# A change to a kernel

A Trainium2 kernel in raw Bass. Each change is traced through the code before it is run; then its result is given, and at the end why.

## The inputs

From the reference program:

~~~python
D_MODEL = 1024
BATCH = 1
SEQ = 256
DEPTH = 2
CHUNK = 64
N_A_LAYERS = DEPTH // 2
N_B_LAYERS = DEPTH - N_A_LAYERS
GMLP_BLOCK = 128
GMLP_WIDTH = D_MODEL
GMLP_GROUPS = 8
GMLP_GROUP_DIM = GMLP_WIDTH // GMLP_GROUPS
N_HEADS = 16
HEAD_DIM = D_MODEL // N_HEADS
LEFT_CHUNKS = 8
BAND = (LEFT_CHUNKS + 1) * CHUNK
PAD = LEFT_CHUNKS * CHUNK
REL_CLIP = 128
REL_SIZE = 2 * REL_CLIP + 1
D_FF = ((8 * D_MODEL // 3 + 127) // 128) * 128
CONV_WIDTH = 3
EPS = 1e-6
NEG_INF = -1e30
PLE_DIM = 256
SB_HEADS = 8
SB_HEAD_DIM = 64
SB_WIDTH = SB_HEADS * SB_HEAD_DIM
RW_HEADS = 8
RW_HEAD_DIM = 64
RW_WIDTH = RW_HEADS * RW_HEAD_DIM
RW_DECAY_LORA = 64
RW_AAA_LORA = 64
RW_GATE_LORA = 160
RW_GN_EPS = 64e-5
RW_IN = 3 * RW_WIDTH + RW_DECAY_LORA + RW_AAA_LORA + RW_GATE_LORA
HYB_IN = 3 * SB_WIDTH + RW_IN
HYB_OUT = SB_WIDTH + RW_WIDTH
MLA_HEADS = 16
MLA_NOPE = 64
MLA_ROPE = 32
MLA_V = 64
MLA_Q_RANK = 384
MLA_KV_RANK = 256
MLA_DOWN = MLA_Q_RANK + MLA_KV_RANK + MLA_ROPE
def setup_inputs(seed=0):
    out = dict(first_inputs(seed))
    for name, value in second_inputs(seed + 1).items():
        if name != "x":
            out[name + "_2"] = value
    return out
def setup_inputs(seed=0):
    import zlib
    import numpy as np
    out = dict(_drawn_inputs(seed))
    spreads = {}
    factors = {'a_v_norm_g': 5.007,
     'a_b_s': 7.592,
     'kv_norm_g': 8.0,
     'b_norm_g': 8.0,
     'f_conv_b': 5.26,
     'ffn_conv_b_2': 8.0,
     'ple_gate_norm_2': 5.866,
     'rw_a0_2': 4.227,
     'rw_k_k_2': 2.999,
     'rw_ln_w_2': 3.168,
     'rw_ln_b_2': 8.0,
     'mla_q_norm_2': 8.0,
     'mla_kv_norm_2': 5.198}
    for name, (base, spread) in spreads.items():
        noise = np.random.default_rng([zlib.crc32(name.encode()), seed]).standard_normal(out[name].shape)
        drawn = base * np.exp(spread * noise) if base else spread * noise
        out[name] = __import__('jax').numpy.asarray(drawn.astype(out[name].dtype))
    for name, factor in factors.items():
        out[name] = (out[name] * factor).astype(out[name].dtype)
    return out
~~~

## The kernel

This version passes the check below. Parts that the changes do not touch are left out, as marked.

~~~python
from contextlib import ExitStack
import numpy as np
import concourse.bass as bass
from concourse import mybir
F32 = mybir.dt.float32
F32R = mybir.dt.float32r
I32 = mybir.dt.int32
ALU = mybir.AluOpType
ACT = mybir.ActivationFunctionType
AX_X = mybir.AxisListType.X
P = 128
T = 256
D = 1024
KD = D // P
FF = 2816
KF = FF // P
PAIRS = KF // 2
CHUNK = 16 * P
RING = 4
# ... lines 20 to 24 left out
HEADS = 16
# ... lines 26 to 31 left out
_PLAN = [("gm_v", 4), ("gm_u", 4), ("gm_o", 4), ("up0", 22), ("dn0", 11),
         ("at_k", 4), ("at_v", 4), ("at_q", 4), ("at_o", 4), ("up1", 22), ("dn1", 11),
         ("hy", 14), ("hy_o", 4), ("up2", 22), ("dn2", 11), ("pl_p0", 1), ("pl_g0", 4),
         ("ml_d", 3), ("ml_q", 3), ("ml_k", 2), ("ml_v", 1), ("ml_o", 4),
         ("up3", 22), ("dn3", 11), ("pl_p1", 1), ("pl_g1", 4)]
C0, NCH = {}, 0
for _name, _n in _PLAN:
    C0[_name] = NCH
# ... lines 40 to 52 left out
OUT_GM, OUT_GATED, OUT_FF0, OUT_KV, OUT_Q, OUT_FF1, OUT_HY, OUT_FF2, OUT_PL0, OUT_FF3, OUT_PL1 = range(11)
N_GM, N_FF0, N_AT, N_FF1, N_FIN1, N_HY, N_FF2, N_PL0, N_ML, N_FF3, N_PL1, N_FIN2 = range(12)
EARLY = {N_FF0: ("f_norm0", 2), N_AT: ("kv_norm", 3), N_FF1: ("f_norm1", 2), N_HY: ("at_norm0", 3),
         N_FF2: ("ff_norm0", 2), N_ML: ("at_norm1", 3), N_FF3: ("ff_norm1", 2)}
EARLY_AT = {n: i for i, n in enumerate(EARLY)}
SCALED_AT = {n: sum(c for m, (_, c) in EARLY.items() if m < n) for n in EARLY}
FINAL_XT = 8 * 11
# ... lines 60 to 65 stand in the diff
    with ExitStack() as ctx:
        def sem(name):
            return ctx.enter_context(nc.semaphore(name))
        def sb(name, shape, dt=F32, where=ctx):
            return where.enter_context(nc.sbuf_tensor(name, shape, dt))
        raw = [sb(f"raw{i}", [P, CHUNK]) for i in range(RING)]
# ... lines 72 to 77 left out
        xB = sb("xB", [P, KD, 2, T], F32R)
        with ExitStack() as ph:
            xt = sb("xt", [P, KD, T], where=ph)
            xA = sb("xA", [P, KD, 2, T], F32R, ph)
# ... lines 82 to 95 left out
            with ExitStack() as f:
# ... lines 97 to 99 left out
                at_bias = sb("at_bias", [P, HEADS, T], where=f)
                at_pr = [sb(f"at_pr{i}", [P, 384], where=f) for i in range(3)]
                at_pt = [sb(f"at_pt{i}", [P, 384], where=f) for i in range(2)]
                at_st = sb("at_st", [P, 3, 2 * HEADS], where=f)
            with ExitStack() as f:
                ml_q = sb("ml_q", [P, HEADS, T], where=f)
                ml_k = sb("ml_k", [P, HEADS, T], where=f)
# ... lines 107 to 110 left out
                ml_st = sb("ml_st", [P, 3, 2 * HEADS], where=f)
                ml_con = sb("ml_con", [P, 384], where=f)
                ml_cs = sb("ml_cs", [P, T], where=f)
                ml_pos = sb("ml_pos", [P, T], I32, f)
                ml_kr = sb("ml_kr", [P, T], where=f)
            ml_bias, ml_fold = ml_con[:, 0:256], ml_con[:, 256:384]
            ml_rs = [t[:, 0:T] for t in ml_pt]
            ml_ang, ml_n = ml_pr[0][:, 0:T], ml_pr[1][:, 0:T]
# ... lines 119 to 141 left out
        ps = ctx.enter_context(nc.psum_tensor("ps", [P, 8, 512], F32))
        eye, ones = eye_ones[:, 0:P], eye_ones[:, P:2 * P]
        def half(bank, h):
            return ps[:, bank, T * h:T * h + T]
# ... lines 146 to 172 left out
        raw_scaled = sem("raw_scaled")
# ... lines 174 to 207 left out
        ml_landed, cs_arg, cs_made, c_evac, kr_made, c_ss, c_rs, c_made, c_hi, c_lo = [
            sem(n) for n in ("ml_landed", "cs_arg", "cs_made", "c_evac", "kr_made", "c_ss", "c_rs", "c_made", "c_hi",
                             "c_lo")]
        up_done, ml_evac, ml_rope, fold_done, kr_spread = [
            sem(n) for n in ("up_done", "ml_evac", "ml_rope", "fold_done", "kr_spread")]
# ... lines 213 to 226 left out
        def early_tile(n):
            return xB if n in (N_HY, N_ML) else xA
# ... lines 229 to 239 left out
        class Chunk:
            def __init__(self, first, it=None):
                self.first, self.it, self.slot = first, it, first % RING
            def count(self, more):
                return self.first + more if self.it is None else self.it * RING + (self.first + more)
            def landed(self):
                n = 16 * (self.first // RING + 1)
                return n if self.it is None else self.it * 16 + n
            def ahead(self):
                if self.it is None and self.first + AHEAD >= NCH:
                    return None
                return Chunk(self.first + AHEAD, self.it)
# ... lines 252 to 258 left out
        def _(sp):
# ... lines 260 to 266 left out
            with sp.Fori(1, NCH // RING) as it:
                for s in range(RING):
                    sp.wait_ge(lo_made, it * RING + (s + 1 - RING))
                    src = stream[bass.ds(it * RING + s, 1)].rearrange("a p n -> p (a n)")
                    sp.dma_start(raw[s][:], src).then_inc(raw_landed[s], 16)
# ... lines 272 to 274 left out
            for b in range(4):
                sp.wait_ge(xt_made, FINAL_XT + 2 * b + 2)
                sp.dma_start(out[:, 2 * b:2 * b + 2], xt[:, 2 * b:2 * b + 2]).then_inc(stored, 16)
            sp.wait_ge(stored, 64)
        @block.gpsimd
        def _(pool):
            def add_squares(n):
                pool.wait_ge(sq_made, 4 * n + 2)
                nc.gpsimd.tensor_tensor(xt[:, 0:2, :], xt[:, 0:2, :], xt[:, 2:4, :], ALU.add).then_inc(sq_added, 1)
# ... lines 284 to 304 left out
            add_squares(N_FF2)
# ... lines 306 to 308 left out
            add_squares(N_ML)
# ... lines 310 to 318 left out
        def _(act):
            own = Own(act, act_own)
            def split_hi(c):
                if c is None:
                    return
                act.wait_ge(raw_landed[c.slot], c.landed())
                at_least(act, chunk_used, c.count(1 - RING))
                nc.scalar.activation(w_hi[c.slot][:], raw[c.slot][:], ACT.Copy).then_inc(hi_made, 1)
            def inverse_root(dst, sums, width, made):
                own.mark(nc.scalar.activation(dst, sums, ACT.Ln, bias=col("eps"), scale=1.0 / width))
                own.wait()
                nc.scalar.activation(dst, dst, ACT.Exp, scale=-0.5).then_inc(made, 1)
            def square(n, b, preload=True):
                if n == 0:
                    act.wait_ge(x_landed[b], 16)
                else:
                    act.wait_ge(h_updated, 4 * (n - 1) + b + 1)
                if b == 2 and preload:
                    nc.scalar.preload_act_table_set("natural_log_exp_and_others")
                if n in EARLY:
                    for k in (2 * b, 2 * b + 1):
                        last = nc.scalar.activation(early_tile(n)[:, k, 0, :], hT[:, k, :], ACT.Copy,
                                                    scale=col(EARLY[n][0], k))
                    last.then_inc(raw_hi, 1)
                nc.scalar.activation(xt[:, 2 * b:2 * b + 2, :], hT[:, 2 * b:2 * b + 2, :],
                                     ACT.Square).then_inc(sq_made, 1)
            def square_norm(n):
                for b in range(4):
                    square(n, b)
                root_norm(n)
            def root_norm(n):
                act.wait_ge(ss_summed, n + 1)
                inverse_root(rs[:], half(4, 0), D, rs_made)
            def round_x(o, dst, ahead=()):
                for u, (lo, hi) in enumerate(UNITS):
                    act.wait_ge(xt_made, 8 * o + hi)
                    nc.scalar.activation(dst[:, lo:hi, 0, :], xt[:, lo:hi, :], ACT.Copy).then_inc(x_hi_made, 1)
# ... lines 356 to 365 stand in the diff
                root_norm(n)
            def ffn(f, n):
                c0, base, both = C0[f"up{f}"], PAIRS * f, f < 2
                goff = KF if both else 0
                def linear(acc, bank, q, off):
                    for b in range(2):
                        j = 2 * q + b if isinstance(q, int) else q * 2 + b
                        last = nc.scalar.activation(acc[:, b, :], half(bank, b), ACT.Identity,
# ... lines 374 to 380 left out
                def round_hid(q, par):
                    act.wait_ge(prod_made, q + (base + 1))
                    nc.scalar.activation(rows(hid, q * 2, 2, 0), up_acc[par][:], ACT.Copy).then_inc(hid_hi, 1)
                def pair(q, par, cu, cg, first=False, second=False):
                    split_hi(cu.ahead())
                    if not first:
                        gate(q - 1, 1 - par)
                    if both:
                        act.wait_ge(chunk_used, cu.count(1))
                        if first:
                            act.wait_ge(raw_scaled, SCALED_AT[n] + 1)
                        if not (first or second):
                            act.wait_ge(hid_lo, q + (base - 1))
                        linear(up_acc[par], 2 * par, q, 0).then_inc(up_lin, 1)
                    split_hi(cg.ahead())
                    if not first:
                        round_hid(q - 1, 1 - par)
                    act.wait_ge(chunk_used, cg.count(1))
                    if first:
                        act.wait_ge(raw_scaled, SCALED_AT[n] + 2)
                    if not (first or second):
                        act.wait_ge(prod_made, q + (base - 1))
                    linear(gate_acc[par], 2 * par + 1, q, goff).then_inc(gate_lin, 1)
                pair(0, 0, Chunk(c0), Chunk(c0 + 1), first=True)
                pair(1, 1, Chunk(c0 + 2), Chunk(c0 + 3), second=True)
                pair(2, 0, Chunk(c0 + 4), Chunk(c0 + 5))
                with act.Fori(0, (PAIRS - 3) // 2) as it:
                    for j in range(2):
                        pair(it * 2 + (3 + j), (3 + j) % 2, Chunk(c0 + 6 + 2 * j, it), Chunk(c0 + 7 + 2 * j, it))
                gate(PAIRS - 1, (PAIRS - 1) % 2)
                round_hid(PAIRS - 1, (PAIRS - 1) % 2)
                d0 = C0[f"dn{f}"]
                with act.Fori(0, 2) as it:
                    for s in range(RING):
                        split_hi(Chunk(d0 + s, it).ahead())
                if f >= 2:
                    act.wait_ge(p_landed, 16 * (f - 1))
                    nc.scalar.activation(pl_x[:, :, 0, :], pl_in[:], ACT.Copy).then_inc(p_hi, 1)
                for s in range(8, PAIRS):
                    split_hi(Chunk(d0 + s).ahead())
            def attention(a, pr, pt, st):
                h0, m0 = HEADS * a, KD * a
                def exponent(h):
                    act.wait_ge(max_made, h0 + h + 1)
                    for t, (lo, hi) in enumerate(((0, P), (P, 384))):
# ... lines 426 to 429 left out
                def copy_turned(h):
# ... lines 431 to 433 left out
                    nc.scalar.activation(pt[h % 2][:], ps[:, 2 + h % 2, 0:384], ACT.Copy).then_inc(turned_copied, 1)
                def round_o(m):
                    act.wait_ge(mixed, h0 + 2 * m + 2)
                    nc.scalar.activation(xB[:, m, 0, :], half(4 + m % 4, 0), ACT.Copy).then_inc(o_hi, 1)
                for i in range(HEADS + 4):
                    if i < HEADS:
                        exponent(i)
                    if 2 <= i <= HEADS + 1:
# ... lines 442 to 444 left out
            split_hi(Chunk(0))
            for b in range(4):
                square(N_GM, b)
# ... lines 448 to 473 left out
            for g in range(12):
                if g >= early:
                    split_hi(Chunk(C0["at_k"] + g).ahead())
                else:
                    act.wait_ge(raw_scaled, SCALED_AT[N_AT] + g + 1)
                act.wait_ge(chunk_used, C0["at_k"] + g + 1)
# ... lines 480 to 496 left out
            c0 = C0["hy"]
# ... lines 498 to 510 left out
            def round_sb(u):
                act.wait_ge(sb_mixed, u + 1)
                nc.scalar.activation(xB[:, u, 0, :], half(3, u % 2), ACT.Copy).then_inc(sb_hi, 1)
# ... lines 514 to 518 left out
            for g in range(14):
# ... lines 520 to 526 left out
                elif g == 4:
                    act.wait_ge(kk_made, 1)
                    nc.scalar.activation(slot[9][:], slot[8][:], ACT.Square).then_inc(kk_sq, 1)
                elif g == 6:
# ... lines 531 to 535 left out
                    for b in range(RBLK):
                        last = nc.scalar.activation(slot[4][:, b, :], half(4 + b // 2, b % 2), ACT.Sigmoid,
                                                    bias=col("rw_a0", b))
                    last.then_inc(a_sig, 1)
                    nc.scalar.preload_act_table_set("natural_log_exp_and_others")
# ... lines 541 to 544 left out
                elif g == 7:
# ... lines 546 to 548 left out
                elif g == 9:
                    act.wait_ge(factors, 1)
                    decay(5, 0, 1.0)
                act.wait_ge(chunk_used, c0 + g + 1)
                if g < EARLY[N_HY][1]:
                    act.wait_ge(raw_scaled, SCALED_AT[N_HY] + g + 1)
                two = ps[:, hy_bank(g), :].rearrange("p (b t) -> p b t", b=2)
                if g < 8:
                    for b in range(2 if g < 7 else 1):
                        last = nc.scalar.activation(mixed_block(2 * g + b), half(hy_bank(g), b), ACT.Copy,
                                                    scale=om_mu[:, 2 * g + b:2 * g + b + 1])
                    last.then_inc(hy_lin, 1)
                elif g < 10:
                    nc.scalar.activation(sb_q[:, 2 * g - 16:2 * g - 14, :], two, ACT.Copy, scale=0.125).then_inc(hy_evac, 1)
                elif g < 12:
                    nc.scalar.activation(sb_k[:, 2 * g - 20:2 * g - 18, :], two, ACT.Copy).then_inc(hy_evac, 1)
                else:
                    nc.scalar.activation(sb_v[:, :, T * (g - 12):T * (g - 11)], two, ACT.Copy).then_inc(hy_evac, 1)
            def copy_product(i, dst):
                for b in range(2):
                    act.wait_ge(mat_done, 2 * i + b + 1)
                    nc.scalar.activation(slot[dst][:, 2 * b:2 * b + 2, :],
                                         ps[:, product_bank(i, b), :].rearrange("p (b t) -> p b t", b=2),
                                         ACT.Copy).then_inc(mat[i], 1)
# ... lines 573 to 588 left out
            split_hi(Chunk(C0["hy_o"]).ahead())
# ... lines 590 to 592 left out
            for b in range(2):
                nc.scalar.activation(slot[12][:, 2 * b:2 * b + 2, :],
                                     ps[:, 4 + b, :].rearrange("p (b t) -> p b t", b=2), ACT.Copy).then_inc(y_made, 1)
# ... lines 596 to 601 left out
                own.mark(nc.scalar.activation(slot[14][:, 2 * b:2 * b + 2, :],
                                              ps[:, b, :].rearrange("p (b t) -> p b t", b=2), ACT.Ln,
                                              bias=col("gn_eps")))
                own.wait()
                nc.scalar.activation(slot[14][:, 2 * b:2 * b + 2, :], slot[14][:, 2 * b:2 * b + 2, :], ACT.Exp,
                                     scale=-0.5).then_inc(y_rstd, 1)
            for b in range(2):
# ... lines 609 to 615 stand in the diff
                n, o = (N_PL0, OUT_PL0) if i == 0 else (N_PL1, OUT_PL1)
                c0 = C0[f"pl_p{i}"]
                square_norm(n)
                round_x(o, xA)
                split_hi(Chunk(c0).ahead())
                for b in range(4):
                    if b < 3:
                        act.wait_ge(e_done, 3 * i + b + 1)
                    else:
                        act.wait_ge(chunk_used, c0 + 1)
# ... lines 626 to 628 left out
                inverse_root(pl_rb[:], half(5, 1), D, e_rs)
                for g in range(4):
                    c = Chunk(c0 + 1 + g)
                    if g < 3:
                        split_hi(c.ahead())
# ... lines 634 to 636 left out
                    nc.scalar.activation(pl_sg[g % 2][:], ps[:, GATE_BANK[g], :].rearrange("p (b t) -> p b t", b=2),
                                         ACT.Sigmoid).then_inc(g_on, 1)
                    if g == 3:
                        nc.scalar.preload_act_table_set("natural_log_exp_and_others")
                    for b in ((), (0,), (1,), (2, 3))[g]:
                        square(n + 1, b, preload=False)
# ... lines 643 to 671 stand in the diff
                    ins = nc.scalar.activation(ml_q[0:64, 2 * g:2 * g + 2, :], two[0:64], ACT.Copy, scale=-MLA_SCALE)
                elif g < 16:
                    ins = nc.scalar.activation(ml_k[0:64, 2 * (g - 8):2 * (g - 8) + 2, :], two[0:64], ACT.Copy)
                else:
# ... lines 676 to 681 stand in the diff
            ffn(3, N_FF3)
            ple(1)
        @block.vector
        def _(dve):
            own = Own(dve, dve_own)
            def link(ins):
                own.mark(ins)
                own.wait()
            def split_lo(c):
                if c is None:
                    return
                dve.wait_ge(hi_made, c.count(1))
                nc.vector.tensor_tensor(w_lo[c.slot][:], raw[c.slot][:], w_hi[c.slot][:].bitcast(F32),
                                        ALU.subtract).then_inc(lo_made, 1)
            def only_split(name, n):
                for j in range(n):
                    split_lo(Chunk(C0[name] + j).ahead())
            def root(n):
                dve.wait_ge(rs_made, n + 1)
            def refine(y, sums, width, tmp):
                link(nc.vector.tensor_tensor(tmp, y, y, ALU.mult))
                link(nc.vector.scalar_tensor_tensor(out=tmp, in0=sums, scalar=EPS * width, in1=tmp, op0=ALU.add, op1=ALU.mult))
                link(nc.vector.tensor_scalar(tmp, tmp, -0.5 / width, 1.5, ALU.mult, ALU.add))
                link(nc.vector.tensor_tensor(y, y, tmp, ALU.mult))
            def rest_x(o, dst, u):
                lo, hi = UNITS[u]
                dve.wait_ge(x_hi_made, 5 * o + u + 1)
                nc.vector.tensor_tensor(dst[:, lo:hi, 1, :], xt[:, lo:hi, :], dst[:, lo:hi, 0, :].bitcast(F32),
                                        ALU.subtract).then_inc(x_lo_made, 1)
            rest_after = {2: 0, 3: 1, 5: 2, 7: 3}
            def scale_x(o, dst, gain, ahead=()):
                for k in range(KD):
                    nc.vector.scalar_tensor_tensor(out=xt[:, k, :], in0=hT[:, k, :], scalar=col(gain, k), in1=rs[:],
# ... lines 715 to 718 left out
                for c in ahead:
                    split_lo(Chunk(c))
            def rest_early(n, b):
                dve.wait_ge(raw_hi, 4 * EARLY_AT[n] + b + 1)
                for k in (2 * b, 2 * b + 1):
                    last = nc.vector.scalar_tensor_tensor(out=early_tile(n)[:, k, 1, :], in0=hT[:, k, :],
                                                          scalar=col(EARLY[n][0], k),
                                                          in1=early_tile(n)[:, k, 0, :].bitcast(F32), op0=ALU.mult,
                                                          op1=ALU.subtract)
                last.then_inc(raw_lo, 1)
            def scale_early(n, i, c, bank):
                dve.wait_ge(chunk_used, c + 1)
                two = ps[:, bank, :].rearrange("p (b t) -> p b t", b=2)
                nc.vector.tensor_tensor(two, two, rs[:].unsqueeze(1).broadcast_to([P, 2, T]),
                                        ALU.mult).then_inc(raw_scaled, 1)
            def add_quarter(b, bank):
# ... lines 735 to 743 stand in the diff
                    if g:
                        rest_early(n, g - 1)
                rest_early(n, 3)
            def ffn(f, n):
                c0, base, both = C0[f"up{f}"], PAIRS * f, f < 2
                goff = KF if both else 0
# ... lines 750 to 752 left out
                def convolve(acc, bank, q, off, nth):
                    for b in range(2):
                        j = q * 2 + b
                        nc.vector.scalar_tensor_tensor(out=acc[:, b, 2:T], in0=half(bank, b)[:, 0:T - 2],
                                                       scalar=dcol(f"cw{f}", j, off), in1=acc[:, b, 2:T],
                                                       op0=ALU.mult, op1=ALU.add).then_inc(tap_done, 1)
                    for b in range(2):
                        j = q * 2 + b
                        dve.wait_ge(tap_done, q * taps + (tap0 + nth + b + 1))
                        last = nc.vector.scalar_tensor_tensor(out=acc[:, b, 1:T], in0=half(bank, b)[:, 0:T - 1],
# ... lines 763 to 765 left out
                def product(q, par):
# ... lines 767 to 770 left out
                    else:
                        up = ps[:, 2 * par, :].rearrange("p (b t) -> p b t", b=2)
                        if isinstance(q, int) and q == 0:
                            dve.wait_ge(raw_scaled, SCALED_AT[n] + 1)
# ... lines 775 to 781 left out
                def pair(q, par, cu, cg, first=False):
                    split_lo(cu.ahead())
                    if first:
                        scale_early(n, 0, c0, 0)
# ... lines 786 to 788 left out
                    if not first:
                        product(q - 1, 1 - par)
                    split_lo(cg.ahead())
                    if first:
                        scale_early(n, 1, c0 + 1, 1)
                    dve.wait_ge(gate_lin, q + (base + 1))
                    convolve(gate_acc[par], 2 * par + 1, q, goff, taps - 2).then_inc(gate_conv, 1)
                    if not first:
                        rest_hid(q - 1, 1 - par)
                pair(0, 0, Chunk(c0), Chunk(c0 + 1), first=True)
                pair(1, 1, Chunk(c0 + 2), Chunk(c0 + 3))
                pair(2, 0, Chunk(c0 + 4), Chunk(c0 + 5))
                with dve.Fori(0, (PAIRS - 3) // 2) as it:
                    for j in range(2):
                        pair(it * 2 + (3 + j), (3 + j) % 2, Chunk(c0 + 6 + 2 * j, it), Chunk(c0 + 7 + 2 * j, it))
                product(PAIRS - 1, (PAIRS - 1) % 2)
                rest_hid(PAIRS - 1, (PAIRS - 1) % 2)
                d0 = C0[f"dn{f}"]
                with dve.Fori(0, 2) as it:
                    for s in range(RING):
                        split_lo(Chunk(d0 + s, it).ahead())
# ... lines 810 to 813 left out
                for s in range(8, PAIRS):
                    split_lo(Chunk(d0 + s).ahead())
# ... lines 816 to 875 left out
            for k in range(KD):
# ... lines 877 to 883 left out
                nc.vector.tensor_tensor(xt[:, k, :], xt[:, k, :], uT[:, k, :], ALU.mult).then_inc(xt_made, 1)
# ... lines 885 to 920 left out
            c0 = C0["hy"]
# ... lines 922 to 1013 left out
            def wide(mask):
                return mask.unsqueeze(1).broadcast_to([P, 8, 64])
# ... lines 1016 to 1037 left out
            split_lo(Chunk(C0["hy_o"]).ahead())
# ... lines 1039 to 1051 left out
            small = lambda bank: ps[:, bank, 0:256].rearrange("p (b i) -> p b i", b=RBLK)
            uall = slot[11][:].rearrange("p c (b i) -> p c b i", b=RBLK)
            for c in range(NRCH):
# ... lines 1055 to 1063 left out
                fade = pend[:, :, c:c + 1].broadcast_to([P, RBLK, 64])
# ... lines 1065 to 1082 left out
                                                            scalar=col("rw_lnb", k), in1=slot[9][:, k, :], op0=ALU.add,
                                                            op1=ALU.add))
                own.wait()
                dve.wait_ge(g_proj, b + 1)
                nc.vector.tensor_tensor(slot[15][:, 2 * b:2 * b + 2, :], slot[15][:, 2 * b:2 * b + 2, :],
                                        ps[:, 2 + b, :].rearrange("p (b t) -> p b t", b=2), ALU.mult).then_inc(ro_made, 1)
            for b in range(2):
# ... lines 1090 to 1096 stand in the diff
            def ple(i):
                n, o = (N_PL0, OUT_PL0) if i == 0 else (N_PL1, OUT_PL1)
                c0 = C0[f"pl_p{i}"]
                root(n)
                scale_x(o, xA, f"pl_gnorm{i}")
                split_lo(Chunk(c0).ahead())
                dve.wait_ge(e_rs, i + 1)
                for k in range(KD):
                    own.mark(nc.vector.scalar_tensor_tensor(out=pl_e[:, k, :], in0=half(k // 2, k % 2),
# ... lines 1106 to 1108 left out
                for g in range(4):
                    c = Chunk(c0 + 1 + g)
                    if g < 2:
                        split_lo(c.ahead())
# ... lines 1113 to 1118 left out
                    if g == 2:
                        split_lo(c.ahead())
                if n + 1 in EARLY:
                    rest_early(n + 1, 3)
                split_lo(c.ahead())
# ... lines 1124 to 1130 left out
            link(nc.vector.tensor_copy(ml_ang, ml_pos[:]))
            link(nc.vector.tensor_scalar(ml_ang, ml_ang, col("freq"), None, ALU.mult))
            link(nc.vector.tensor_scalar(ml_n, ml_ang, 1.0 / two_pi, col("turn"), ALU.mult, ALU.add))
            link(nc.vector.tensor_scalar(ml_n, ml_n, magic, None, ALU.add))
            link(nc.vector.tensor_scalar(ml_n, ml_n, magic, None, ALU.subtract))
            for c in (c1, c2, c3):
                link(nc.vector.scalar_tensor_tensor(out=ml_ang, in0=ml_n, scalar=-c, in1=ml_ang, op0=ALU.mult, op1=ALU.add))
            link(nc.vector.tensor_scalar(ml_ang, ml_ang, col("phase"), None, ALU.add))
# ... lines 1139 to 1173 stand in the diff
            scale_x(OUT_FF3, xB, "ff_norm1")
            ffn(3, N_FF3)
            ple(1)
            root(N_FIN2)
            for k in range(KD):
                nc.vector.scalar_tensor_tensor(out=xt[:, k, :], in0=hT[:, k, :], scalar=col("fin2", k), in1=rs[:],
                                               op0=ALU.mult, op1=ALU.mult).then_inc(xt_made, 1)
        @block.tensor
        def _(pe):
            def three(out, wh, wl, xh, xl, start, stop):
                nc.tensor.matmul(out, wh, xh, start=start, stop=False, skip_group_check=True)
                nc.tensor.matmul(out, wh, xl, start=False, stop=False, skip_group_check=True)
                return nc.tensor.matmul(out, wl, xh, start=False, stop=stop, skip_group_check=True)
            def three_natural(out, xh, xl, wh, wl, start, stop):
                nc.tensor.matmul(out, xh, wh, start=start, stop=False, skip_group_check=True)
                nc.tensor.matmul(out, xh, wl, start=False, stop=False, skip_group_check=True)
                return nc.tensor.matmul(out, xl, wh, start=False, stop=stop, skip_group_check=True)
            def plain(out, lhsT, rhs, start=True, stop=True):
                return nc.tensor.matmul(out, lhsT, rhs, start=start, stop=stop, skip_group_check=True)
            def weight(c, i, n=1):
                return w_hi[c.slot][:, P * i:P * (i + n)], w_lo[c.slot][:, P * i:P * (i + n)]
            def keep_clock(n, bank=6):
                for _ in range(n):
                    plain(ps[:, bank, 0:P], ones, ones)
            def sum_quarters(n, quarters, idle=True):
                for b in quarters:
# ... lines 1200 to 1207 left out
                    for k in (2 * b, 2 * b + 1):
                        last = plain(half(4, 0), ones, xt[:, k, :], k == 0, k == KD - 1)
# ... lines 1210 to 1213 left out
            def wide_chunk(c, bank, x, ready=None, between={}, blocks=2):
                pe.wait_ge(lo_made, c.count(1))
                for k in range(KD):
                    if k in between:
                        between[k]()
                    if ready is not None:
                        ready(k, x_hi_made)
                        for part in range(2):
                            for b in range(blocks):
                                plain(half(bank, b), weight(c, 2 * k + b)[part], x[:, k, 0, :],
                                      k == 0 and b == 0 and part == 0, False)
                        ready(k, x_lo_made)
                        for b in range(blocks):
                            last = plain(half(bank, b), weight(c, 2 * k + b)[0], x[:, k, 1, :], False, k == KD - 1)
                        continue
                    for b in range(blocks):
                        last = three(half(bank, b), *weight(c, 2 * k + b), x[:, k, 0, :], x[:, k, 1, :],
                                     k == 0 and b == 0, k == KD - 1)
                last.then_inc(chunk_used, 1)
            def natural_chunk(c, bank, x, ready=None):
                pe.wait_ge(lo_made, c.count(1))
                for k in range(KD):
                    if ready is not None:
                        ready(k, x_lo_made)
                    for t in range(2):
                        last = three_natural(half(bank, t), x[:, k, 0, P * t:P * t + P], x[:, k, 1, P * t:P * t + P],
                                             *weight(c, 2 * k, 2), k == 0 and t == 0, k == KD - 1)
                last.then_inc(chunk_used, 1)
            def x_ready(o):
                def ready(k, made):
                    for u, (lo, _) in enumerate(UNITS):
# ... lines 1245 to 1252 left out
            def early_chunk(n, c, bank):
                wide_chunk(c, bank, early_tile(n), early_ready(n), {5: lambda: sum_quarters(n, range(4), idle=False)})
            def ffn(f, n, o):
                c0, base, both = C0[f"up{f}"], PAIRS * f, f < 2
# ... lines 1257 to 1292 left out
            def attention(a, q, k, v, pr, pt):
                h0, m0 = HEADS * a, KD * a
                def scores(h):
# ... lines 1296 to 1298 left out
                    plain(ps[:, h % 2, P:384], q(h)[:, P:T], k(h)).then_inc(scored, 1)
# ... lines 1300 to 1306 left out
                def mix(h):
# ... lines 1308 to 1313 left out
                    plain(out[:, P:T], v[:, 1, 64 * h:64 * h + 64], pt[h % 2][:, T:384], start=False).then_inc(mixed, 1)
# ... lines 1315 to 1368 left out
            def stick_scores(u):
                if u >= 2:
                    pe.wait_ge(arg_made, u - 1)
                for i in range(2):
                    bank = 4 + 2 * (u % 2) + i
# ... lines 1374 to 1377 left out
            def stick_after(u):
                pe.wait_ge(log_made, u + 1)
                for i in range(2):
                    bank = 4 + 2 * (u % 2) + i
# ... lines 1382 to 1393 left out
            c0 = C0["hy"]
# ... lines 1395 to 1400 left out
            for g in range(14):
# ... lines 1402 to 1416 left out
                if g == 5:
# ... lines 1418 to 1420 left out
                    for t in range(2):
                        plain(ps[:, 2 + t, :], wlal[:, P * t:P * t + P], lora_w[:, 0, :]).then_inc(w_proj, 1)
# ... lines 1423 to 1512 left out
            co = [Chunk(C0["hy_o"] + g) for g in range(4)]
            def out_rows(g, k):
                for b in range(2):
                    last = three(half(4 + g, b), *weight(co[g], 2 * k + b), xB[:, k, 0, :], xB[:, k, 1, :],
                                 k == 0 and b == 0, k == KD - 1)
                return last
            pe.wait_ge(lo_made, co[3].count(1))
            fill = [(g, k) for g in (2, 3) for k in range(4)]
            for c in range(NRCH):
                if c:
                    pe.wait_ge(ch_st, c)
                for p, s, hf in each():
                    last = plain(ps[s, 0, 64 * p:64 * p + 64], tile(12, hf, p, c), tile(6, hf, p, c), stop=c == 0)
                    if c:
                        last = plain(ps[s, 0, 64 * p:64 * p + 64], tile(8, hf, p, c), state((c - 1) % 2, p, s), start=False)
# ... lines 1528 to 1530 left out
                for p, s, hf in each():
                    last = plain(ps[s, 1, 64 * p:64 * p + 64], tile(1, hf, p, c), state(2, p, s))
# ... lines 1533 to 1537 left out
                if c < NRCH - 1:
                    for p, s, hf in each():
                        plain(ps[s, 2, 64 * p:64 * p + 64], tile(3, hf, p, c), u(p, s), stop=False)
                        last = plain(ps[s, 2, 64 * p:64 * p + 64], tile(5, hf, p, c), tile(6, hf, p, c), start=False)
                    last.then_inc(ch_s, 1)
                for p, s, hf in each():
                    out = ps[s, 4 + p // 2, T * (p % 2) + RCH * c:T * (p % 2) + RCH * c + RCH]
                    if c:
                        plain(out, state((c - 1) % 2, p, s), tile(0, hf, p, c), stop=False)
                    plain(out, u(p, s), tile(13, hf, p, c), start=c == 0, stop=False)
                    last = plain(out, tile(6, hf, p, c), tile(14, hf, p, c), start=False)
            last.then_inc(ch_y, 1)
            for b in range(RBLK):
                for k in range(2):
                    last = plain(half(2 + b // 2, b % 2), lora_w[:, 2 + k, P * b:P * b + P], gl[:, k, :], k == 0, k == 1)
# ... lines 1553 to 1566 left out
            ffn(2, N_FF2, OUT_FF2)
            def ple(i):
                n, o = (N_PL0, OUT_PL0) if i == 0 else (N_PL1, OUT_PL1)
                c = Chunk(C0[f"pl_p{i}"])
                pe.wait_ge(p_lo, i + 1)
                pe.wait_ge(lo_made, c.count(1))
                for b in range(KD):
                    if b == 5:
                        sum_quarters(n, range(4), idle=False)
                    for k in range(2):
                        last = three(half(b // 2, b % 2), *weight(c, KD * k + b), pl_x[:, k, 0, :], pl_x[:, k, 1, :],
# ... lines 1578 to 1581 left out
                for g in range(4):
                    if g == 3:
                        pe.wait_ge(e_rs, i + 1)
                    early = {}
                    if g == 3 and n + 1 not in EARLY:
                        early = {7: lambda: sum_quarters(n + 1, (0, 1))}
                    wide_chunk(Chunk(C0[f"pl_g{i}"] + g), GATE_BANK[g], xA, x_ready(o) if g == 0 else None, early)
                    if g == 0:
                        pe.wait_ge(e_evac, 4 * i + 4)
                        for k in range(KD):
# ... lines 1592 to 1628 stand in the diff
                    elif h % 2 and k == kn - 1:
                        last.then_inc(up_done, 1)
            c = Chunk(C0["ml_v"])
            pe.wait_ge(lo_made, c.count(1))
            for i in range(4):
# ... lines 1634 to 1640 stand in the diff
            pe.wait_ge(ml_evac, 20)
            pe.wait_ge(ml_rope, 8)
            pe.wait_ge(kr_spread, 2)
            attention(1, lambda h: ml_q[:, h, :], lambda h: ml_k[:, h, :], ml_v, ml_pr, ml_pt)
            pe.wait_ge(o_lo, 16)
            project("ml_o", xB, None)
# ... lines 1647 to 1666 left out
def _constants():
    i = np.arange(P)
    s = np.arange(64)
    eye, ones = np.eye(P), np.ones((P, P))
    after = (i[:, None] > i[None, :])
# ... lines 1672 to 1680 left out
    hyc = np.concatenate([eye, ones, after, tri, head, head / 64.0, cum, cum_x] + small, 1)
# ... lines 1682 to 1685 left out
def kernel(**inputs):
# ... lines 1687 to 1700 left out
    uq = a["mla_w_uq_2"][0].reshape(384, HEADS, 96)
    uq = np.concatenate([uq, uq[:, :, 80:96], uq[:, :, 64:80]], 2).reshape(384, HEADS * P)
    ukv = a["mla_w_ukv_2"][0].reshape(256, HEADS, P)
    uk = np.concatenate([ukv[:, :, :64], zeros(256, HEADS, 64)], 2).reshape(256, HEADS * P)
    uv = np.ascontiguousarray(ukv[:, :, 64:]).reshape(256, HEADS * 64)
# ... lines 1706 to 1763 left out
~~~

## The check

Each version is built for the chip and then run in the instruction-level simulator with its race detector on. The run must end, and the outputs must be finite and agree with the reference within bounds. A version can fail by a data race, a semaphore race, a deadlock, NaN or inf, wrong values, a read of memory that it has not written, or a refusal by the build. The simulator fills memory that was never written with NaN and refuses most reads of bytes that still belong to an earlier tile. The race detector takes semaphore waits and drains, with what follows from them, as order. Queue order serves between TensorE's matmuls and transposes, except in the row-tile case below; on another engine it does not order a compute instruction's write after an earlier compute instruction's read, whatever the distance. It also counts as data races, when nothing orders them, two engines on one PSUM bank and 32-partition quadrant, reads included; two matmuls from different row tiles of one tiling mode into one bank and quadrant; and two Pool instructions in which different Q7 cores both read or both write the same 16 partitions, the cores being counted from each operand's start partition. A wait on an engine's compute instruction covers its earlier compute instructions. Most reads of SBUF or PSUM bytes last written under another tensor's name are refused, padding included.

## Change 1, to the kernel above

~~~diff
--- before.py
+++ after.py
@@ -60,6 +60,7 @@
 FILL = (3, 9)
 GATE_BANK = (4, 6, 7, 5)
 UNITS = ((0, 1), (1, 2), (2, 4), (4, 6), (6, 8))
+ML_SPLITS = (0, 2, 3, 5, 8, 12, 16)
 BESIDE = 5
 EVACS = {4: 2, 8: 2, 14: 2, 16: 2}
 def build(nc, stream, x_t, vecs, wst, bsp, rel, hyc, w0, lora, mlc, pos, p_t, out):
@@ -356,10 +357,9 @@
                     if u == 2:
                         for c in ahead:
                             split_hi(Chunk(c))
-            def split_and_square(name, n, first=0):
+            def split_and_square(name, n):
                 for g in range(4):
-                    if g >= first:
-                        split_hi(Chunk(C0[name] + g).ahead())
+                    split_hi(Chunk(C0[name] + g).ahead())
                     if g:
                         square(n, g - 1)
                 square(n, 3)
@@ -609,7 +609,14 @@
                 act.wait_ge(ro_made, b + 1)
                 nc.scalar.activation(xB[:, 4 + 2 * b:6 + 2 * b, 0, :], slot[15][:, 2 * b:2 * b + 2, :],
                                      ACT.Copy).then_inc(ro_hi, 1)
-            split_and_square("hy_o", N_FF2, 1)
+            co = C0["hy_o"]
+            split_hi(Chunk(co + 1).ahead())
+            square(N_FF2, 0)
+            split_hi(Chunk(co + 2).ahead())
+            for b in range(1, 4):
+                square(N_FF2, b)
+            split_hi(Chunk(co + 3).ahead())
+            root_norm(N_FF2)
             round_x(OUT_FF2, xB)
             ffn(2, N_FF2)
             def ple(i):
@@ -643,29 +650,34 @@
                 split_hi(c.ahead())
                 root_norm(n + 1)
             ple(0)
-            act.wait_ge(cs_arg, 1)
-            nc.scalar.activation(ml_cs[:], ml_ang, ACT.Sin).then_inc(cs_made, 1)
             c0 = C0["ml_d"]
-            for g in range(3):
-                split_hi(Chunk(c0 + g).ahead())
+            def latent(g):
                 act.wait_ge(raw_scaled, SCALED_AT[N_ML] + g + 1)
                 n = 2 if g < 2 else 1
                 two = ps[:, g, 0:n * T].rearrange("p (b t) -> p b t", b=n)
                 nc.scalar.activation(ml_c[:, 2 * g:2 * g + n, :], two, ACT.Copy)
                 nc.scalar.activation(xt[:, 2 * g:2 * g + n, :], two, ACT.Square).then_inc(c_evac, 1)
+            def latent_norm(j):
+                act.wait_ge(c_ss, j + 1)
+                inverse_root(ml_rs[j], half(4 + j, 0), (384, 256)[j], c_rs)
+                for k in ((0, 1, 2), (3, 4))[j]:
+                    act.wait_ge(c_made, k + 1)
+                    nc.scalar.activation(xA[:, k, 0, :], xt[:, k, :], ACT.Copy).then_inc(c_hi, 1)
+            split_hi(Chunk(c0).ahead())
+            act.wait_ge(cs_arg, 1)
+            nc.scalar.activation(ml_cs[:], ml_ang, ACT.Sin).then_inc(cs_made, 1)
             nc.scalar.preload_act_table_set("natural_log_exp_and_others")
-            for j, width in enumerate((384, 256)):
-                act.wait_ge(c_ss, j + 1)
-                inverse_root(ml_rs[j], half(4 + j, 0), width, c_rs)
-            for k in range(5):
-                act.wait_ge(c_made, k + 1)
-                nc.scalar.activation(xB[:, k, 0, :], xt[:, k, :], ACT.Copy).then_inc(c_hi, 1)
-            act.wait_ge(fold_done, 1)
-            src = ps[64:128, 6, 0:T].unsqueeze(1).broadcast_to([64, HEADS // 2, T])
-            nc.scalar.activation(ml_k[64:128, 0:HEADS // 2, :], src, ACT.Copy).then_inc(kr_spread, 1)
+            latent(0)
+            latent(1)
+            latent_norm(0)
+            split_hi(Chunk(c0 + 1).ahead())
+            latent(2)
+            latent_norm(1)
             for g in range(20):
-                if g in (0, 2, 5, 8, 12, 16):
-                    split_hi(Chunk(C0["ml_q"] + (0, 2, 5, 8, 12, 16).index(g)).ahead())
+                if g == 8:
+                    act.wait_ge(fold_done, 1)
+                    src = ps[64:128, 6, 0:T].unsqueeze(1).broadcast_to([64, HEADS // 2, T])
+                    nc.scalar.activation(ml_k[64:128, 0:HEADS // 2, :], src, ACT.Copy).then_inc(kr_spread, 1)
                 wait_up(act, g)
                 two = ps[:, g % 4, :].rearrange("p (b t) -> p b t", b=2)
                 if g < 8:
@@ -676,6 +688,8 @@
                     t, n = divmod(g - 16, 2)
                     ins = nc.scalar.activation(ml_v[:, t, 512 * n:512 * n + 512], ps[:, g % 4, :], ACT.Copy)
                 ins.then_inc(ml_evac, 1)
+                if g in ML_SPLITS:
+                    split_hi(Chunk(C0["ml_q"] - 1 + ML_SPLITS.index(g)).ahead())
             attention(1, ml_pr, ml_pt, ml_st)
             split_and_square("ml_o", N_FF3)
             round_x(OUT_FF3, xB)
@@ -735,9 +749,9 @@
                 nc.vector.tensor_tensor(hT[:, 2 * b:2 * b + 2, :], hT[:, 2 * b:2 * b + 2, :],
                                         ps[:, bank, :].rearrange("p (b t) -> p b t", b=2),
                                         ALU.add).then_inc(h_updated, 1)
-            def add_projection(name, n, first=0):
+            def add_projection(name, n, splits=True):
                 for g in range(4):
-                    if g >= first:
+                    if splits or g == 1:
                         split_lo(Chunk(C0[name] + g).ahead())
                     dve.wait_ge(chunk_used, C0[name] + g + 1)
                     add_quarter(g, 4 + g)
@@ -1090,7 +1104,9 @@
                 dve.wait_ge(ro_hi, b + 1)
                 nc.vector.tensor_tensor(xB[:, 4 + 2 * b:6 + 2 * b, 1, :], slot[15][:, 2 * b:2 * b + 2, :],
                                         xB[:, 4 + 2 * b:6 + 2 * b, 0, :].bitcast(F32), ALU.subtract).then_inc(ro_lo, 1)
-            add_projection("hy_o", N_FF2, 1)
+            add_projection("hy_o", N_FF2, splits=False)
+            for g in (2, 3):
+                split_lo(Chunk(C0["hy_o"] + g).ahead())
             root(N_FF2)
             scale_x(OUT_FF2, xB, "ff_norm0")
             ffn(2, N_FF2)
@@ -1139,35 +1155,44 @@
             lim = 3.1415925
             nc.vector.tensor_scalar(ml_ang, ml_ang, lim, -lim, ALU.min, ALU.max).then_inc(cs_arg, 1)
             root(N_ML)
-            for g in range(3):
-                split_lo(Chunk(C0["ml_d"] + g).ahead())
-                scale_early(N_ML, g, C0["ml_d"] + g, g)
-            dve.wait_ge(c_evac, 3)
-            dve.wait_ge(cs_made, 1)
-            nc.vector.tensor_tensor(ml_kr[64:128, :], half(2, 1)[64:128], ml_cs[64:128, :], ALU.mult).then_inc(kr_made, 1)
-            for j in range(2):
+            c0 = C0["ml_d"]
+            def scale_latent(j):
                 dve.wait_ge(c_rs, j + 1)
                 refine(ml_rs[j], half(4 + j, 0), (384, 256)[j], ml_pr[2][:, 0:T])
                 for k in ((0, 1, 2), (3, 4))[j]:
                     gain = col("q_norm", k) if j == 0 else col("c_norm", k - 3)
                     nc.vector.scalar_tensor_tensor(out=xt[:, k, :], in0=ml_c[:, k, :], scalar=gain, in1=ml_rs[j],
                                                    op0=ALU.mult, op1=ALU.mult).then_inc(c_made, 1)
+            def rest_latent(j):
                 for k in ((0, 1, 2), (3, 4))[j]:
                     dve.wait_ge(c_hi, k + 1)
-                    nc.vector.tensor_tensor(xB[:, k, 1, :], xt[:, k, :], xB[:, k, 0, :].bitcast(F32),
+                    nc.vector.tensor_tensor(xA[:, k, 1, :], xt[:, k, :], xA[:, k, 0, :].bitcast(F32),
                                             ALU.subtract).then_inc(c_lo, 1)
-            dve.wait_ge(fold_done, 2)
-            src = ps[64:128, 7, 0:T].unsqueeze(1).broadcast_to([64, HEADS // 2, T])
-            nc.vector.tensor_copy(ml_k[64:128, HEADS // 2:HEADS, :], src).then_inc(kr_spread, 1)
+            scale_early(N_ML, 0, c0, 0)
+            scale_early(N_ML, 1, c0 + 1, 1)
+            split_lo(Chunk(c0).ahead())
+            scale_latent(0)
+            rest_latent(0)
+            scale_early(N_ML, 2, c0 + 2, 2)
+            split_lo(Chunk(c0 + 1).ahead())
+            dve.wait_ge(cs_made, 1)
+            dve.wait_ge(c_evac, 3)
+            nc.vector.tensor_tensor(ml_kr[64:128, :], half(2, 1)[64:128], ml_cs[64:128, :], ALU.mult).then_inc(kr_made, 1)
+            scale_latent(1)
+            rest_latent(1)
             for g in range(20):
-                if g in (0, 2, 5, 8, 12, 16):
-                    split_lo(Chunk(C0["ml_q"] + (0, 2, 5, 8, 12, 16).index(g)).ahead())
+                if g == 8:
+                    dve.wait_ge(fold_done, 2)
+                    src = ps[64:128, 7, 0:T].unsqueeze(1).broadcast_to([64, HEADS // 2, T])
+                    nc.vector.tensor_copy(ml_k[64:128, HEADS // 2:HEADS, :], src).then_inc(kr_spread, 1)
                 if g < 8:
                     wait_up(dve, g)
                     nc.vector.scalar_tensor_tensor(
                         out=ml_q[64:128, 2 * g:2 * g + 2, :], in0=ps[64:128, g % 4, :].rearrange("p (b t) -> p b t", b=2),
                         scalar=-MLA_SCALE, in1=ml_cs[64:128, :].unsqueeze(1).broadcast_to([64, 2, T]), op0=ALU.mult,
                         op1=ALU.mult).then_inc(ml_rope, 1)
+                if g in ML_SPLITS:
+                    split_lo(Chunk(C0["ml_q"] - 1 + ML_SPLITS.index(g)).ahead())
             attention(1, ml_pr, ml_st, lambda h, t: ml_bias[:, P:T] if t == 0 else ml_bias[:, 0:T])
             add_projection("ml_o", N_FF3)
             root(N_FF3)
@@ -1592,37 +1617,40 @@
                             last = plain(half(5, 1), ones, pl_sq[:, k, :], k == 0, k == KD - 1)
                         last.then_inc(e_ss, 1)
             ple(0)
+            def latent_sums(j):
+                ks = ((0, 1, 2), (3, 4))[j]
+                for k in ks:
+                    pe.wait_ge(c_evac, k // 2 + 1)
+                    last = plain(half(4 + j, 0), ones, xt[:, k, :], k == ks[0], k == ks[-1])
+                last.then_inc(c_ss, 1)
             for g in range(3):
                 c = Chunk(C0["ml_d"] + g)
                 if g == 0:
                     early_chunk(N_ML, c, 0)
                 else:
-                    wide_chunk(c, g, early_tile(N_ML))
-            for j, ks in enumerate(((0, 1, 2), (3, 4))):
-                for k in ks:
-                    pe.wait_ge(c_evac, k // 2 + 1)
-                    last = plain(half(4 + j, 0), ones, xt[:, k, :], k == ks[0], k == ks[-1])
-                last.then_inc(c_ss, 1)
-            pe.wait_ge(kr_made, 1)
-            for bank in (6, 7):
-                plain(ps[:, bank, 0:T], ml_fold[64:128, :], ml_kr[64:128, :]).then_inc(fold_done, 1)
-            group = 0
-            pe.wait_ge(c_evac, 3)
+                    wide_chunk(c, g, early_tile(N_ML), None, {3: lambda: latent_sums(0)} if g == 2 else {})
             for kn, name, k0 in ((3, "ml_q", 0), (2, "ml_k", 3)):
                 for i in range(HEADS * kn):
                     h, k = divmod(i, kn)
+                    if kn == 3 and i == 6:
+                        latent_sums(1)
                     c = Chunk(C0[name] + i // 16)
                     if i % 16 == 0:
                         pe.wait_ge(lo_made, c.count(1))
                     if h % 2 == 0 and k == 0:
                         g = h // 2 + (8 if kn == 2 else 0)
+                        if g == 2:
+                            pe.wait_ge(kr_made, 1)
+                        elif g == 4:
+                            for bank in (6, 7):
+                                plain(ps[:, bank, 0:T], ml_fold[64:128, :], ml_kr[64:128, :]).then_inc(fold_done, 1)
                         if g >= 4:
                             pe.wait_ge(ml_evac, g - 3)
                             if g < 12:
                                 pe.wait_ge(ml_rope, g - 3)
                     if i < kn:
                         pe.wait_ge(c_lo, k0 + k + 1)
-                    last = three(half(g % 4, h % 2), *weight(c, i % 16), xB[:, k0 + k, 0, :], xB[:, k0 + k, 1, :],
+                    last = three(half(g % 4, h % 2), *weight(c, i % 16), xA[:, k0 + k, 0, :], xA[:, k0 + k, 1, :],
                                  k == 0, k == kn - 1)
                     if i % 16 == 15:
                         last.then_inc(chunk_used, 1)
@@ -1634,7 +1662,7 @@
                 t, n = divmod(i, 2)
                 pe.wait_ge(ml_evac, 16 + i - 3)
                 for k in range(2):
-                    last = three_natural(ps[:, (16 + i) % 4, :], xB[:, 3 + k, 0, P * t:P * t + P], xB[:, 3 + k, 1, P * t:P * t + P],
+                    last = three_natural(ps[:, (16 + i) % 4, :], xA[:, 3 + k, 0, P * t:P * t + P], xA[:, 3 + k, 1, P * t:P * t + P],
                                          *weight(c, KD * k + 4 * n, 4), k == 0, k == 1)
                 last.then_inc(chunk_used if i == 3 else up_done, 1)
             keep_clock(4)
~~~

### Trace

1. The diff, in its own order.
 - `ML_SPLITS` is a new 7-entry tuple of ints.
 - ACT `split_and_square` loses `first`; the ACT `hy_o` tail is rewritten inline (three splits, four squares, `root_norm`).
 - ACT `ml_d`: `latent` and `latent_norm` are interleaved, the rounded latents move from `xB` to `xA`, and the `ml_k` spread moves to g == 8. Splits in the 20-group loop move after the evacuation.
 - DVE `add_projection`: `splits=False` keeps only the g == 1 split, and the other two follow the call.
 - DVE `ml_d`: the same interleaving, with `scale_latent`, `rest_latent`, `xA` and the g == 8 spread.
 - PE: `latent_sums(0)` goes inside chunk 2 of `ml_d`, `latent_sums(1)` goes at i == 6, the `kr_made` wait at g == 2, the folds into banks 6 and 7 at g == 4, operands come from `xA`, and the block waits go.

2. `AHEAD` is on a left-out line. PE's `pe.wait_ge(lo_made, co[3].count(1))`, together with the single earlier `split_hi(Chunk(C0["hy_o"]).ahead())`, fits 3, which is used below. A split of `Chunk(c).ahead()` then makes chunk c+3 and waits `chunk_used` >= c, since `c.count(1 - RING)` gives c+3-3.

3. `hy_o`, with co as its first chunk. ACT makes hi of co+4 (`chunk_used` >= co+1), squares 0, makes co+5 (>= co+2), squares 1 to 3, then makes co+6 (>= co+3). By `split_hi(Chunk(co + 1).ahead())` the first of these is chunk co+4, so the three are co+4, co+5, co+6. DVE makes lo co+4 before quarter 1, and co+5 and co+6 after all quarters. Both engines keep chunk order, so the `hi_made` and `lo_made` counts hold.

4. Can this tail deadlock? `rest_early(n, 3)` on DVE waits for square 3, which on ACT follows only h_updated and the co+5 split. PE's early FF2 chunk is co+4, whose lo is made at g == 1, and its `sum_quarters` need squares that do not wait on lo co+5. ACT's `root_norm` waits `ss_summed` from that chunk, and DVE makes the remaining los before `root(N_FF2)` from his that ACT issued earlier. `raw` for co+6 needs lo of co+2, long made. There is no cycle.

5. `ml_d`, d as first chunk. `ple` ends with the split of its last gate chunk, d-1, giving d+2; so all three `ml_d` chunks exist. New splits: d+3, d+4, then seven from `Chunk(C0["ml_q"] - 1 + index)`, which is d+2+index, giving d+5 to d+11. Before: three plus six, also d+3 to d+11. The total matches.

6. Hand run of the first part. PE finishes chunks d and d+1 into banks 0 and 1. DVE scales both; ACT `latent(0)` and `latent(1)` bring `c_evac` to 2. PE in chunk d+2 at k = 3 waits `c_evac` 1, 1, 2 for k = 0, 1, 2 and writes bank 4; bank 2 is still accumulating, which is another bank, so `first_mm` there does not touch it (the Trainium skill's PSUM page confines the clear to the output's bank). No wait in that chain needs chunk d+2, so the mid-chunk wait ends.

7. Bank 4 afterwards: ACT `inverse_root` reads after `c_ss` 1, DVE `refine` after `c_rs` 1. Its earlier reader was ACT's `root_norm(N_ML)`, older on ACT than the `c_evac` PE waits for. Closed.

8. Is `xt` safe? `scale_latent(0)` writes k = 0, 1, 2; PE's reads ended at `c_ss` 1, passed on through `c_rs`. k = 3 was written by `latent(1)` and stays until `latent_sums(1)`. `latent(2)` writes `xt[:, 4:5]` only. `ml_c` k = 2 is covered by the earlier-instruction rule on ACT.

9. Is `xA` free while ACT writes it? Its last readers are PE in the gate chunks of `ple`, ending with d-1. ACT has waited `chunk_used` >= d in the first split and has raw_scaled behind it; DVE's reads in `rest_x` precede `x_lo_made`, which PE awaited. DVE's writes of `[:, k, 1, :]` follow its own wait for `chunk_used` d+1. PE reads under `c_lo` k+1. PE's reads of `xB` in chunk d+2 are not overwritten. `xA` sits in `ph`, with the `ml_` tensors nested inside it, so its bytes are distinct. N_FF3 rewrites `xA` only after `h_updated`, behind `ml_v`.

10. Second part. DVE: `scale_early(2)` after `chunk_used` d+3, lo d+4 (ACT made that hi before `latent(2)`), then `c_evac` 3, then `ml_kr` from bank 2. The read of scaled bank 2 is ordered through raw_scaled, ACT and `c_evac`, and ACT's read of bank 2 is over.

11. PE's `ml_q`. i = 0: lo d+3, `c_lo` 1 to 3, bank 0; the ACT and DVE uses of banks 0 and 1 precede `c_lo`. At i = 6 `latent_sums(1)` waits `c_evac` 2 for k = 3 and 3 for k = 4 and writes bank 5. At i = 12, g = 2, `kr_made` guards bank 2. At i = 16 lo d+4 is needed, made before `scale_latent(1)`. At i = 24, g = 4, the folds go out, then `ml_evac` 1 and `ml_rope` 1.

12. Does `ml_evac` 1 come? ACT first passes `latent_norm(1)`: `c_ss` 2 from i = 6, then `c_made` 4 and 5 from DVE. In `scale_latent(1)` and `rest_latent(1)` DVE waits for other engines only on `c_rs` and `c_hi`. No dependence on i >= 24. At i = 32 (g = 5) lo d+5 comes after evacuation 0. Closed.

13. Later splits: g = 2 makes d+6, needing `chunk_used` d+3; g = 3 d+7, needing d+4 (i = 15); g = 5 d+8, needing d+5 (i = 31, group 5 ends at 35); g = 8 d+9, needing d+6 (i = 47); g = 12 d+10, needing d+7; g = 16 d+11, needing d+8. Each follows a group already produced. `ml_k` begins with d+6, ready after g = 2. `up_done` counting is unchanged; the body of `wait_up` is left out.

14. Folds: `kr_made` covers the operand and, through `c_evac`, the older ACT users of banks 6 and 7. Readers at g == 8 wait `fold_done` 1 and 2. `keep_clock(4)` rewrites bank 6 after `ml_evac` 16, which follows ACT's copy. The fold uses rows 64 to 127, but no matmul from another row tile of its tiling mode writes these banks with nothing ordering the two. `kr_spread` 2 still gates attention. The removed `c_evac` 3 wait is replaced by `c_lo` for banks 0 and 1, and `kr_made` for bank 2.

15. Sin precedes the Ln/Exp preload; the Copy and Square that follow sit in every set, by the Trainium skill's ScalarE page. `group` has no remaining use.

16. The riskiest access is the `xA` write during chunk d+2; the `chunk_used` wait in the first `split_hi` closes it. No fault was found; the forecast is a pass, with remaining doubt in left-out lines.

Verdict before the run: it passes the check (chance of passing: 88 in 100).

### Result

The version passed the check.

## Why change 1 passed

A near version failed with a data race:

~~~text
PsumBankConflict: PSUM bank conflict (core 0): Activation READ(ps) and the earlier DVE READ(ps) both use PSUM bank 2, partitions 64-95, and nothing orders them: the earlier instruction is DVE instruction #965 and engine Activation is only synchronized with DVE instructions through #964.
Prior Instruction I-4076 : DVE TensorTensor wait:S[raw_scaled]>=15 out=[dt.float32@ml_kr_set+16384:[[256, 64], [1, 256]]] in=[dt.float32@ps_set+263424:[[4096, 64], [1, 256]], dt.float32@ml_cs_set+16384:[[256, 64], [1, 256]]] op=AluOpType.mult  update:S[kr_made]++1
[cut]
~~~

From that version to this one (the hunks that bear on the fault; 6 others are left out):

~~~diff
--- before.py
+++ after.py
@@ -1169,21 +1169,18 @@
                     nc.vector.tensor_tensor(xA[:, k, 1, :], xt[:, k, :], xA[:, k, 0, :].bitcast(F32),
                                             ALU.subtract).then_inc(c_lo, 1)
-            split_lo(Chunk(c0).ahead())
             scale_early(N_ML, 0, c0, 0)
             scale_early(N_ML, 1, c0 + 1, 1)
-            split_lo(Chunk(c0 + 1).ahead())
+            split_lo(Chunk(c0).ahead())
             scale_latent(0)
             rest_latent(0)
             scale_early(N_ML, 2, c0 + 2, 2)
+            split_lo(Chunk(c0 + 1).ahead())
             dve.wait_ge(cs_made, 1)
-            dve.wait_ge(raw_scaled, SCALED_AT[N_ML] + 3)
+            dve.wait_ge(c_evac, 3)
             nc.vector.tensor_tensor(ml_kr[64:128, :], half(2, 1)[64:128], ml_cs[64:128, :], ALU.mult).then_inc(kr_made, 1)
             scale_latent(1)
             rest_latent(1)
-            split_lo(Chunk(c0 + 2).ahead())
             for g in range(20):
-                if g in (0, 2, 5, 8, 12, 16):
-                    split_lo(Chunk(C0["ml_q"] + (0, 2, 5, 8, 12, 16).index(g)).ahead())
-                if g == 4:
+                if g == 8:
                     dve.wait_ge(fold_done, 2)
                     src = ps[64:128, 7, 0:T].unsqueeze(1).broadcast_to([64, HEADS // 2, T])
@@ -1640,6 +1640,7 @@
                     if h % 2 == 0 and k == 0:
                         g = h // 2 + (8 if kn == 2 else 0)
-                        if g == 4:
+                        if g == 2:
                             pe.wait_ge(kr_made, 1)
+                        elif g == 4:
                             for bank in (6, 7):
                                 plain(ps[:, bank, 0:T], ml_fold[64:128, :], ml_kr[64:128, :]).then_inc(fold_done, 1)
~~~

The riskiest place is PSUM bank 2, which holds the third latent group. ACT's `latent(2)` reads `ps[:, 2, 0:256]` in all partitions, and DVE reads `half(2, 1)[64:128]` for `ml_kr`. Both follow `scale_early(N_ML, 2, c0 + 2, 2)`.

The check counts two engines reading one bank and quadrant with nothing ordering them as a data race; the PSUM page says two such reads at once collide on the chip.

Here `dve.wait_ge(c_evac, 3)` precedes the `ml_kr` product. `c_evac` rises on `latent(2)`'s Square, so it covers the Copy too.

The near version had `dve.wait_ge(raw_scaled, SCALED_AT[N_ML] + 3)`, that is 12 + 3 = 15, the value in I-4076. DVE itself raises that semaphore. ACT could start `latent(2)` once it reached 15, so ACT was synchronized through DVE #964 (likely the scaling) but not with #965, the `ml_kr` read. The message does not print the ACT instruction; `latent(2)` is likely.

A second line matters: `pe.wait_ge(kr_made, 1)` at g == 2 keeps PE from rewriting bank 2 at i = 12 before DVE's read. The near version waited only at g == 4, so that pair also looks unordered there (not run).

The trace in hindsight. The forecast was right. Step 10 decided it: "then `c_evac` 3, then `ml_kr` from bank 2". Step 11 adds the other half, "at i = 12, g = 2, `kr_made` guards bank 2".

One step is false and another is partly unsupported. Step 4 says square 3 "follows only h_updated and the co+5 split"; the co+4 split also precedes it on ACT, waiting `chunk_used` >= co+1. The conclusion stands, since co+5 already needs co+2. Step 15 credits the ScalarE page with Square in every set; the page names relu, copy, identity and abs as the functions in every set, so for Square the claim has no support there.

Step 16 named the `xA` write as riskiest; the near run points to bank 2 instead.

Step 2 inferred `AHEAD` as 3, and steps 3 to 5 and 11 to 13 rest on it. Step 13 left `wait_up` open. The pass settles, for the simulator, the doubts about chunk counts, `xA` reuse and deadlock.

To carry over. When a change moves a read of a PSUM bank and 32-partition quadrant that another engine also reads, check that one of the two reads is ordered after the other, for example by a wait raised by that engine's last read or a later compute instruction of it; a wait on the shared producer alone does not order them. Check as well that the next matmul into that bank and quadrant is ordered after the moved read.
